# Rescheduling of the differential-attention phase: lambda scalars computed during the feed-forward, attention steps redistributed between matmul groups, rope and normalisation work moved between engines

A Trainium2 kernel in Tile, reviewed for correctness before it was run.

## The reference

~~~python
import jax, jax.numpy as jnp
from jax import lax
import numpy as np
D_MODEL = 1024
BATCH = 1
SEQ = 256
DEPTH = 1
CHUNK = 64
SG_BLOCK = 128
A_WIDTH = 1024
A_GROUPS = 8
A_GROUP_DIM = A_WIDTH // A_GROUPS
B_WIDTH = 1024
B_GROUPS = 8
CONV_WIDTH = 3
D_FF = 4 * D_MODEL
N_BRANCHES = 2
EPS = 1e-6
IN_COLS = 2 * A_WIDTH + 3 * B_WIDTH + N_BRANCHES * D_MODEL
def rmsnorm(x, g):
    xf = x.astype(jnp.float32)
    y = xf * lax.rsqrt(jnp.mean(xf * xf, axis=-1, keepdims=True) + EPS)
    return (y * g.astype(jnp.float32)).astype(x.dtype)
def chunk_mask():
    c = jnp.arange(SG_BLOCK) // CHUNK
    return c[None, :] <= c[:, None]
def spatial_gating(u, v, w_s, b_s):
    bsz, s, _ = v.shape
    vb = v.reshape(bsz, s // SG_BLOCK, SG_BLOCK, A_GROUPS, A_GROUP_DIM)
    w = jnp.where(chunk_mask()[None], w_s, jnp.zeros_like(w_s))
    mixed = jnp.einsum('gij,bnjgc->bnigc', w, vb) + b_s.T[None, None, :, :, None]
    return u * mixed.reshape(bsz, s, A_WIDTH)
def causal_dwconv(z, w):
    s = z.shape[1]
    zp = jnp.pad(z, ((0, 0), (CONV_WIDTH - 1, 0), (0, 0)))
    y = w[0] * zp[:, 0:s]
    for k in range(1, CONV_WIDTH):
        y = y + w[k] * zp[:, k:k + s]
    return y
def first_inputs(seed: int = 0) -> dict:
    key = jax.random.key(seed)
    ks = jax.random.split(key, 16)
    f32 = jnp.float32
    nrm = lambda k, shape, scale: jax.random.normal(k, shape, f32) * scale
    return {
        "x": nrm(ks[0], (BATCH, SEQ, D_MODEL), 1.0),
        "norm_mix_g": 1.0 + nrm(ks[1], (DEPTH, D_MODEL), 0.1),
        "w_in": nrm(ks[2], (DEPTH, D_MODEL, IN_COLS), D_MODEL ** -0.5),
        "b_gate": nrm(ks[3], (DEPTH, N_BRANCHES * D_MODEL), 0.01),
        "norm_v_g": 1.0 + nrm(ks[4], (DEPTH, A_WIDTH), 0.1),
        "w_s": nrm(ks[5], (DEPTH, A_GROUPS, SG_BLOCK, SG_BLOCK), SG_BLOCK ** -0.5),
        "b_s": 1.0 + nrm(ks[6], (DEPTH, A_GROUPS, SG_BLOCK), 0.1),
        "conv_w": nrm(ks[7], (DEPTH, CONV_WIDTH, B_WIDTH), CONV_WIDTH ** -0.5),
        "w_proj_a": nrm(ks[8], (DEPTH, A_WIDTH, D_MODEL), A_WIDTH ** -0.5),
        "w_proj_b": nrm(ks[9], (DEPTH, B_WIDTH, D_MODEL), B_WIDTH ** -0.5),
        "w_out": nrm(ks[10], (DEPTH, D_MODEL, D_MODEL), D_MODEL ** -0.5),
        "norm_ff_g": 1.0 + nrm(ks[11], (DEPTH, D_MODEL), 0.1),
        "w_ff1": nrm(ks[12], (DEPTH, D_MODEL, D_FF), D_MODEL ** -0.5),
        "w_ff2": nrm(ks[13], (DEPTH, D_FF, D_MODEL), D_FF ** -0.5),
        "norm_final_g": 1.0 + nrm(ks[14], (D_MODEL,), 0.1),
    }
def first_block(x, norm_mix_g, w_in, b_gate, norm_v_g, w_s, b_s, conv_w, w_proj_a, w_proj_b,
              w_out, norm_ff_g, w_ff1, w_ff2, norm_final_g):
    split_at = [A_WIDTH, 2 * A_WIDTH, 2 * A_WIDTH + B_WIDTH, 2 * A_WIDTH + 2 * B_WIDTH,
                2 * A_WIDTH + 3 * B_WIDTH, 2 * A_WIDTH + 3 * B_WIDTH + D_MODEL]
    for l in range(DEPTH):
        h = rmsnorm(x, norm_mix_g[l])
        proj = jnp.einsum('bsd,dc->bsc', h, w_in[l])
        u, v, bg, cg, xs, ga, gb = jnp.split(proj, split_at, axis=-1)
        ga = ga + b_gate[l, :D_MODEL]
        gb = gb + b_gate[l, D_MODEL:]
        u = jax.nn.gelu(u, approximate=False)
        v = rmsnorm(jax.nn.gelu(v, approximate=False), norm_v_g[l])
        a = spatial_gating(u, v, w_s[l], b_s[l])
        c = bg * causal_dwconv(cg * xs, conv_w[l])
        m = (jax.nn.sigmoid(ga) * jnp.einsum('bsc,cd->bsd', a, w_proj_a[l])
             + jax.nn.sigmoid(gb) * jnp.einsum('bsc,cd->bsd', c, w_proj_b[l]))
        x = x + jnp.einsum('bsd,de->bse', m, w_out[l])
        hf = rmsnorm(x, norm_ff_g[l])
        z = jax.nn.relu(jnp.einsum('bsd,df->bsf', hf, w_ff1[l]))
        x = x + jnp.einsum('bsf,fd->bsd', z * z, w_ff2[l])
    return rmsnorm(x, norm_final_g)
DEPTH_2 = 2
Q_BLOCK = 128
ROPE_THETA = 500000.0
NORM_EPS = 1e-6
N_MIXERS = 2
DA_HEADS = 8
DA_HEAD_DIM = D_MODEL // (2 * DA_HEADS)
DA_ROT = DA_HEAD_DIM // 4
MLA_HEADS = 16
MLA_Q_RANK = 384
MLA_KV_RANK = 256
MLA_NOPE = 64
MLA_ROPE = 32
MLA_V = 64
FFN_HIDDEN = 2816
N_DA_LAYERS = (DEPTH_2 + N_MIXERS - 1) // N_MIXERS
N_MLA_LAYERS = DEPTH_2 // N_MIXERS
def rms_norm(x, g):
    xf = x.astype(jnp.float32)
    y = xf * lax.rsqrt(jnp.mean(xf * xf, axis=-1, keepdims=True) + NORM_EPS)
    return (y * g.astype(jnp.float32)).astype(x.dtype)
def rope_tables(seq_len, rot_dim):
    inv = ROPE_THETA ** (-jnp.arange(0, rot_dim, 2, dtype=jnp.float32) / rot_dim)
    ang = jnp.arange(seq_len, dtype=jnp.float32)[:, None] * inv[None, :]
    return jnp.cos(ang), jnp.sin(ang)
def apply_rope(x, cos, sin):
    shape = (x.shape[1],) + (1,) * (x.ndim - 3) + (cos.shape[-1],)
    c = cos.reshape(shape).astype(x.dtype)
    s = sin.reshape(shape).astype(x.dtype)
    x1, x2 = jnp.split(x, 2, axis=-1)
    return jnp.concatenate([x1 * c - x2 * s, x2 * c + x1 * s], axis=-1)
def chunk_mask_2(blk, seq_len):
    q_pos = blk * Q_BLOCK + jnp.arange(Q_BLOCK)
    k_pos = jnp.arange(seq_len)
    return (k_pos[None, :] // CHUNK) <= (q_pos[:, None] // CHUNK)
def to_blocks(t):
    b, s = t.shape[0], t.shape[1]
    return jnp.moveaxis(t.reshape((b, s // Q_BLOCK, Q_BLOCK) + t.shape[2:]), 1, 0)
def from_blocks(t):
    t = jnp.moveaxis(t, 0, 1)
    return t.reshape((t.shape[0], t.shape[1] * t.shape[2]) + t.shape[3:])
def masked_softmax(s, mask):
    s = jnp.where(mask, s, jnp.finfo(jnp.float32).min)
    return jax.nn.softmax(s, axis=-1)
def diff_attention(h, w_qkv, lq1, lk1, lq2, lk2, subln_g, w_o, lambda_init, cos, sin):
    b, s, _ = h.shape
    qkv = h @ w_qkv
    q, k, v = jnp.split(qkv, 3, axis=-1)
    q = q.reshape(b, s, DA_HEADS, 2, DA_HEAD_DIM)
    k = k.reshape(b, s, DA_HEADS, 2, DA_HEAD_DIM)
    v = v.reshape(b, s, DA_HEADS, 2 * DA_HEAD_DIM)
    q = jnp.concatenate([apply_rope(q[..., :DA_ROT], cos, sin), q[..., DA_ROT:]], axis=-1)
    k = jnp.concatenate([apply_rope(k[..., :DA_ROT], cos, sin), k[..., DA_ROT:]], axis=-1)
    lam = (jnp.exp(jnp.sum(lq1.astype(jnp.float32) * lk1.astype(jnp.float32)))
           - jnp.exp(jnp.sum(lq2.astype(jnp.float32) * lk2.astype(jnp.float32)))
           + lambda_init)
    scale = DA_HEAD_DIM ** -0.5
    def block(args):
        qb, blk = args
        sc = jnp.einsum('bqhcd,bkhcd->bhcqk', qb, k).astype(jnp.float32) * scale
        p = masked_softmax(sc, chunk_mask_2(blk, s)[None, None, None])
        a = p[:, :, 0] - lam * p[:, :, 1]
        return jnp.einsum('bhqk,bkhe->bqhe', a.astype(v.dtype), v)
    nb = s // Q_BLOCK
    o = from_blocks(lax.map(block, (to_blocks(q), jnp.arange(nb))))
    o = rms_norm(o, subln_g) * (1.0 - lambda_init)
    return o.reshape(b, s, D_MODEL) @ w_o
def mla_attention(h, w_in, q_norm_g, kv_norm_g, w_uq, w_ukv, w_o, cos, sin):
    b, s, _ = h.shape
    proj = h @ w_in
    c_q = rms_norm(proj[..., :MLA_Q_RANK], q_norm_g)
    c_kv = rms_norm(proj[..., MLA_Q_RANK:MLA_Q_RANK + MLA_KV_RANK], kv_norm_g)
    k_pe = apply_rope(proj[..., MLA_Q_RANK + MLA_KV_RANK:], cos, sin)
    q = (c_q @ w_uq).reshape(b, s, MLA_HEADS, MLA_NOPE + MLA_ROPE)
    q_nope = q[..., :MLA_NOPE]
    q_pe = apply_rope(q[..., MLA_NOPE:], cos, sin)
    kv = (c_kv @ w_ukv).reshape(b, s, MLA_HEADS, MLA_NOPE + MLA_V)
    k_nope = kv[..., :MLA_NOPE]
    v = kv[..., MLA_NOPE:]
    scale = (MLA_NOPE + MLA_ROPE) ** -0.5
    def block(args):
        qn, qp, blk = args
        sc = (jnp.einsum('bqhd,bkhd->bhqk', qn, k_nope)
              + jnp.einsum('bqhr,bkr->bhqk', qp, k_pe)).astype(jnp.float32) * scale
        p = masked_softmax(sc, chunk_mask_2(blk, s)[None, None])
        return jnp.einsum('bhqk,bkhe->bqhe', p.astype(v.dtype), v)
    nb = s // Q_BLOCK
    o = from_blocks(lax.map(block, (to_blocks(q_nope), to_blocks(q_pe), jnp.arange(nb))))
    return o.reshape(b, s, MLA_HEADS * MLA_V) @ w_o
def conv_ffn(h, w_up, conv_w, conv_b, w_down):
    u = h @ w_up
    c = lax.conv_general_dilated(
        u, conv_w[:, None, :].astype(u.dtype), window_strides=(1,),
        padding=[(CONV_WIDTH - 1, 0)], dimension_numbers=('NWC', 'WIO', 'NWC'),
        feature_group_count=u.shape[-1]) + conv_b
    g, val = jnp.split(c, 2, axis=-1)
    return (jax.nn.silu(g) * val) @ w_down
def second_inputs(seed: int = 0) -> dict:
    key = jax.random.key(seed)
    ks = jax.random.split(key, 24)
    f32 = jnp.float32
    def nrm(k, shape, scale):
        return jax.random.normal(k, shape, f32) * scale
    def gain(k, shape):
        return 1.0 + 0.01 * jax.random.normal(k, shape, f32)
    mla_in = MLA_Q_RANK + MLA_KV_RANK + MLA_ROPE
    return {
        "x": jax.random.normal(ks[0], (BATCH, SEQ, D_MODEL), f32),
        "attn_norm_g": gain(ks[1], (DEPTH_2, D_MODEL)),
        "ffn_norm_g": gain(ks[2], (DEPTH_2, D_MODEL)),
        "da_w_qkv": nrm(ks[3], (N_DA_LAYERS, D_MODEL, 3 * D_MODEL), D_MODEL ** -0.5),
        "da_lam_q1": nrm(ks[4], (N_DA_LAYERS, DA_HEAD_DIM), 0.1),
        "da_lam_k1": nrm(ks[5], (N_DA_LAYERS, DA_HEAD_DIM), 0.1),
        "da_lam_q2": nrm(ks[6], (N_DA_LAYERS, DA_HEAD_DIM), 0.1),
        "da_lam_k2": nrm(ks[7], (N_DA_LAYERS, DA_HEAD_DIM), 0.1),
        "da_subln_g": gain(ks[8], (N_DA_LAYERS, 2 * DA_HEAD_DIM)),
        "da_w_o": nrm(ks[9], (N_DA_LAYERS, D_MODEL, D_MODEL), D_MODEL ** -0.5),
        "mla_w_in": nrm(ks[10], (N_MLA_LAYERS, D_MODEL, mla_in), D_MODEL ** -0.5),
        "mla_q_norm_g": gain(ks[11], (N_MLA_LAYERS, MLA_Q_RANK)),
        "mla_kv_norm_g": gain(ks[12], (N_MLA_LAYERS, MLA_KV_RANK)),
        "mla_w_uq": nrm(ks[13], (N_MLA_LAYERS, MLA_Q_RANK, MLA_HEADS * (MLA_NOPE + MLA_ROPE)), MLA_Q_RANK ** -0.5),
        "mla_w_ukv": nrm(ks[14], (N_MLA_LAYERS, MLA_KV_RANK, MLA_HEADS * (MLA_NOPE + MLA_V)), MLA_KV_RANK ** -0.5),
        "mla_w_o": nrm(ks[15], (N_MLA_LAYERS, MLA_HEADS * MLA_V, D_MODEL), (MLA_HEADS * MLA_V) ** -0.5),
        "ffn_w_up": nrm(ks[16], (DEPTH_2, D_MODEL, 2 * FFN_HIDDEN), D_MODEL ** -0.5),
        "ffn_conv_w": nrm(ks[17], (DEPTH_2, CONV_WIDTH, 2 * FFN_HIDDEN), CONV_WIDTH ** -0.5),
        "ffn_conv_b": nrm(ks[18], (DEPTH_2, 2 * FFN_HIDDEN), 0.01),
        "ffn_w_down": nrm(ks[19], (DEPTH_2, FFN_HIDDEN, D_MODEL), FFN_HIDDEN ** -0.5),
        "final_norm_g": gain(ks[20], (D_MODEL,)),
    }
def second_block(x, attn_norm_g, ffn_norm_g, da_w_qkv, da_lam_q1, da_lam_k1, da_lam_q2, da_lam_k2,
              da_subln_g, da_w_o, mla_w_in, mla_q_norm_g, mla_kv_norm_g, mla_w_uq, mla_w_ukv,
              mla_w_o, ffn_w_up, ffn_conv_w, ffn_conv_b, ffn_w_down, final_norm_g):
    s = x.shape[1]
    cos_da, sin_da = rope_tables(s, DA_ROT)
    cos_mla, sin_mla = rope_tables(s, MLA_ROPE)
    for i in range(DEPTH_2):
        h = rms_norm(x, attn_norm_g[i])
        j = i // N_MIXERS
        if i % N_MIXERS == 0:
            lambda_init = 0.8 - 0.6 * float(np.exp(-0.3 * i))
            x = x + diff_attention(h, da_w_qkv[j], da_lam_q1[j], da_lam_k1[j], da_lam_q2[j],
                                   da_lam_k2[j], da_subln_g[j], da_w_o[j], lambda_init,
                                   cos_da, sin_da)
        else:
            x = x + mla_attention(h, mla_w_in[j], mla_q_norm_g[j], mla_kv_norm_g[j],
                                  mla_w_uq[j], mla_w_ukv[j], mla_w_o[j], cos_mla, sin_mla)
        h = rms_norm(x, ffn_norm_g[i])
        x = x + conv_ffn(h, ffn_w_up[i], ffn_conv_w[i], ffn_conv_b[i], ffn_w_down[i])
    return rms_norm(x, final_norm_g)
def setup_inputs(seed=0):
    out = dict(first_inputs(seed))
    for name, value in second_inputs(seed + 1).items():
        if name != "x":
            out[name + "_2"] = value
    return out
def reference(
    x, norm_mix_g, w_in, b_gate, norm_v_g, w_s, b_s, conv_w, w_proj_a, w_proj_b, w_out,
    norm_ff_g, w_ff1, w_ff2, norm_final_g, attn_norm_g_2, ffn_norm_g_2, da_w_qkv_2, da_lam_q1_2,
    da_lam_k1_2, da_lam_q2_2, da_lam_k2_2, da_subln_g_2, da_w_o_2, mla_w_in_2, mla_q_norm_g_2,
    mla_kv_norm_g_2, mla_w_uq_2, mla_w_ukv_2, mla_w_o_2, ffn_w_up_2, ffn_conv_w_2, ffn_conv_b_2,
    ffn_w_down_2, final_norm_g_2,
):
    x = first_block(
        x, norm_mix_g, w_in, b_gate, norm_v_g, w_s, b_s, conv_w, w_proj_a, w_proj_b, w_out,
        norm_ff_g, w_ff1, w_ff2, norm_final_g,
    )
    return second_block(
        x, attn_norm_g_2, ffn_norm_g_2, da_w_qkv_2, da_lam_q1_2, da_lam_k1_2, da_lam_q2_2,
        da_lam_k2_2, da_subln_g_2, da_w_o_2, mla_w_in_2, mla_q_norm_g_2, mla_kv_norm_g_2,
        mla_w_uq_2, mla_w_ukv_2, mla_w_o_2, ffn_w_up_2, ffn_conv_w_2, ffn_conv_b_2,
        ffn_w_down_2, final_norm_g_2,
    )
_drawn_inputs = setup_inputs
def setup_inputs(seed=0):
    import zlib
    import numpy as np
    out = dict(_drawn_inputs(seed))
    spreads = {}
    factors = {'b_gate': 8.0,
     'attn_norm_g_2': 5.714,
     'ffn_norm_g_2': 7.228,
     'da_lam_q1_2': 8.0,
     'da_lam_k1_2': 3.233,
     'da_lam_q2_2': 2.768,
     'da_subln_g_2': 7.923,
     'mla_q_norm_g_2': 25.026,
     'mla_kv_norm_g_2': 30.852,
     'ffn_conv_b_2': 6.789,
     'final_norm_g_2': 32.211}
    for name, (base, spread) in spreads.items():
        noise = np.random.default_rng([zlib.crc32(name.encode()), seed]).standard_normal(out[name].shape)
        drawn = base * np.exp(spread * noise) if base else spread * noise
        out[name] = __import__('jax').numpy.asarray(drawn.astype(out[name].dtype))
    for name, factor in factors.items():
        out[name] = (out[name] * factor).astype(out[name].dtype)
    return out
~~~

## The kernel before

This version passed the check below.

Parts that the change does not touch are left out, as marked.

~~~python
from collections import deque
from contextlib import ExitStack
import numpy as np
import concourse.bass as bass
import concourse.tile as tile
from concourse import mybir
from concourse._compat import with_exitstack
F32 = mybir.dt.float32
F32R = mybir.dt.float32r
AF = mybir.ActivationFunctionType
ALU = mybir.AluOpType
AX = mybir.AxisListType
P = 128
T = 256
D = 1024
KD = D // P
EPS = 1e-6
CONV = 3
FF_T = 32
HID_T = 22
HID = HID_T * P
DA_SCALE = 64 ** -0.5
MLA_SCALE = 96 ** -0.5
LAMBDA_INIT = 0.8 - 0.6 * float(np.exp(-0.3 * 0))
WARM = 11
NEG = float(np.finfo(np.float32).min)
_PAR = [
# ... lines 28 to 36 left out
PAR_N = _n
# ... lines 38 to 66 left out
class Builder:
    AHEAD = 3
    UNIT_BUFS = 7
    RAW_BUFS = 6
    RAW_AHEAD = 5
    def __init__(self, ctx, tc, a):
# ... lines 73 to 75 left out
        self.const = ent(tc.tile_pool(name="const", bufs=1))
        self.rawp = ent(tc.tile_pool(name="raw", bufs=self.RAW_BUFS))
        self.unitp = ent(tc.tile_pool(name="unit", bufs=self.UNIT_BUFS))
        self.act = ent(tc.tile_pool(name="act", bufs=1))
        self.ps = ent(tc.tile_pool(name="ps", bufs=1, space=bass.MemoryType.PSUM))
# ... lines 81 to 84 left out
    def t(self, shape, tag, bufs, dt=F32):
        return self.act.tile(shape, dt, tag=tag, bufs=bufs, name=self.name(tag))
# ... lines 87 to 92 left out
    def mm_bank(self):
        return self.ps.tile([P, 2, T], F32, tag="mm", bufs=4, name=self.name("mm"))
    def at_bank(self):
        return self.ps.tile([P, 2, T], F32, tag="at", bufs=4, name=self.name("at"))
    def par(self, name, i=0):
        c = PAR_AT[name] + i
        return self.par_sb[:, c:c + 1]
# ... lines 100 to 108 left out
    def run(self):
# ... lines 110 to 122 left out
        def load_to(i):
            while done["raw"] <= min(i, len(raws) - 1):
                r = raws[done["raw"]]
                r.tile = self.rawp.tile([P, 1024], F32, tag="raw", name=self.name("raw"))
# ... lines 127 to 132 left out
        def split_to(i):
            while done["split"] <= min(i, len(order) - 1):
# ... lines 135 to 137 left out
                hi = self.unitp.tile([P, 1024], F32R, tag="hi", name=self.name("hi"))
                lo = self.unitp.tile([P, 1024], F32R, tag="lo", name=self.name("lo"))
# ... lines 140 to 155 left out
    def mm3(self, out, wh, wl, xh, xl, start, stop):
        self.mm(out, wh, xh, start, False)
        self.mm(out, wh, xl, False, False)
        self.mm(out, wl, xh, False, stop)
    def cols(self, banks, u, n, kk, stride, xh, xl, first, last, tiles=None):
        for c in tiles if tiles is not None else range(n):
            o = kk * stride + c * P
            self.mm3(banks[c // 2][:, c % 2, :], u.hi[:, o:o + P], u.lo[:, o:o + P], xh, xl,
                     first and c % 2 == 0, last)
    def pulse(self):
        ps = self.at_bank().rearrange("p a t -> p (a t)")
        for i in range(4):
            self.nc.tensor.transpose(ps[:, i * P:(i + 1) * P], self.x[:, i, 0:P], self.ident)
    def group(self, units, banks, ncol, xh, xl, nk=KD, between=None, bank=None):
        per = nk // len(units)
        for k in range(nk):
# ... lines 172 to 178 left out
            for f in (between or {}).get(k, ()):
                self.step(f)
    def rows(self, units, banks, ks, first, last, xh, xl, final=None):
        bank = self.row_bank
        if final is None:
# ... lines 184 to 190 left out
        for pr in range(4):
# ... lines 192 to 198 left out
            self.step(fn, *units)
    def norm_in(self, gain, second=None):
        self.xh = self.b8(F32R)
        self.xl = self.b8(F32R)
# ... lines 203 to 205 left out
    def square_sum(self, pr, acc, sq):
# ... lines 207 to 209 left out
        return acc
    def norm_pair(self, pr, squares=True):
        nc = self.nc
        for k in (2 * pr, 2 * pr + 1):
# ... lines 214 to 221 left out
    def norm_squares(self, pr):
# ... lines 223 to 237 left out
        if pr == 3:
            for s in (self.ss, self.ssb) if self.second else (self.ss,):
                nc.gpsimd.tensor_tensor(s[:, 0, :], s[:, 0, :], s[:, 1, :], op=ALU.add)
    def sum_by_token(self, ss):
        ps = self.at_bank()
        for b in range(2):
            self.nc.tensor.matmul(ps[:, 0, b:b + 1], ss[:, b * P:(b + 1) * P], self.ones[:, 0:1],
                                  start=True, stop=True)
        return ps[:, 0, 0:2]
    def mean_sq(self, ss, n):
        ms = self.t([P, 2], "tiny", 16)
        self.nc.vector.tensor_scalar(ms, self.sum_by_token(ss), 1.0 / n, EPS, op0=ALU.mult,
# ... lines 250 to 260 left out
    def bcast(self, d, tag="rbc"):
# ... lines 262 to 266 left out
        return out
    def over2(self, ap):
        return ap.unsqueeze(1).to_broadcast([P, 2, T])
    def scaled(self, bank, r):
        o = self.t2()
        self.nc.vector.tensor_tensor(o, bank, self.over2(r), op=ALU.mult)
        return o
    def halves(self, src, hi, lo, eng=None):
        self.nc.scalar.copy(hi, src)
        (eng or self.nc.vector).tensor_tensor(lo, src, hi.bitcast(F32), op=ALU.subtract)
    def residual(self, pr, bank):
        xp = self.x[:, 2 * pr:2 * pr + 2, :]
        self.nc.vector.tensor_tensor(xp, bank, xp, op=ALU.add)
    def preload(self, func):
        self.nc.scalar.activation(self.t([P, 8], "pre", 2), self.mhalf, func)
    def setup(self):
        nc, a = self.nc, self.a
        self.xg = self.const.tile([P, 8 + 8 * T], F32, name="xg")
        self.x = self.xg[:, 8:].rearrange("p (k t) -> p k t", t=T)
        self.ones = self.const.tile([P, P], F32, name="ones")
        self.mhalf = self.const.tile([P, 8], F32, name="mhalf")
# ... lines 288 to 293 left out
        self.par_sb = self.const.tile([P, PAR_N], F32, name="par")
        self.ident = self.const.tile([P, P], F32, name="ident")
        self.wsT = self.b4([8, P])
        self.bs = self.b4([8, P])
        self.da_tab = self.const.tile([P, 2, T], F32, name="da_tab")
        self.kp_tab = self.const.tile([P, 2, T], F32, name="kp_tab")
# ... lines 300 to 307 left out
        self.gg = self.const.tile([P, 8], F32, name="gg")
    def first_norm(self, pr):
        if pr == 0:
            self.norm_in(lambda k: self.xg[:, k:k + 1])
        self.norm_pair(pr, False)
    def stats(self, out, n=D, ss=None):
        def one():
            out["rt"] = self.rsqrt(self.mean_sq((ss or (lambda: self.ss[:, 0, :]))(), n))
            out["d"] = self.diag(out["rt"])
        def two():
            out["r"] = self.bcast(out["d"])
        return one, two
    def token_group(self, units, banks, nk, xh, xl, first=None, between=None):
        per = nk // len(units)
        for k in range(nk):
# ... lines 323 to 336 left out
    def mixer(self):
# ... lines 338 to 345 left out
        vb = [[], []]
        def v_evac(h):
            if h == 0:
                bufs["v"] = self.t([P, 2, D], "b8", 7)
# ... lines 350 to 367 left out
        N = lambda pr: lambda: self.first_norm(pr)
# ... lines 369 to 449 left out
        for h in range(2):
            sg = {}
            for s in range(2):
                bk = []
                self.group(g[10 + 2 * s + h], bk, 4, xh, xl)
                def s_evac(s=s, bk=bk, h=h, sg=sg):
                    sg[s] = self.b4([4, T])
                    for i in range(2):
# ... lines 458 to 464 left out
            self.group(wa[4 * h:4 * h + 4], pa, 4,
                       lambda k: bufs["ah"][:, k, :], lambda k: bufs["al"][:, k, :])
            self.group(wb[4 * h:4 * h + 4], pb, 4,
                       lambda k: bufs["ch"][:, k, :], lambda k: bufs["cl"][:, k, :])
            def m_evac(h=h, pa=pa, pb=pb, sg=sg):
                m[h] = (self.b4([4, T], F32R), self.b4([4, T], F32R))
                for i in range(2):
# ... lines 472 to 474 left out
                    nc.vector.tensor_tensor(t_, pb[i], sg[1][:, sl, :], op=ALU.mult)
                    nc.vector.tensor_tensor(t, t, t_, op=ALU.add)
                    self.halves(t, m[h][0][:, sl, :], m[h][1][:, sl, :])
            self.step(m_evac)
        wo = self.weights(a["w_out"], 2048, 2)
        ob = []
        mh, ml = lambda k: m[k // 4][0][:, k % 4, :], lambda k: m[k // 4][1][:, k % 4, :]
        self.row_bank = self.at_bank
        self.rows(wo[:5], ob, range(5), 0, 7, mh, ml)
        def final(pr, bank):
            if pr == 0:
                self.norm_in(lambda k: self.par("g_ff", k))
            self.residual(pr, bank)
            self.norm_pair(pr)
        self.rows(wo[5:], ob, range(5, 8), 0, 7, mh, ml, final)
    def conv(self, y, z, name, k, n, bias):
        nc = self.nc
        w = [self.par(name, i * n + k) for i in range(3)]
        if bias is None:
            nc.scalar.activation(y, z, AF.Copy, scale=w[2])
        else:
            nc.scalar.activation(y, z, AF.Identity, scale=w[2], bias=bias)
        for d in (1, 2):
            nc.vector.scalar_tensor_tensor(out=y[:, d:], in0=z[:, :T - d], scalar=w[2 - d],
                                           in1=y[:, d:], op0=ALU.mult, op1=ALU.add)
    def ff(self):
        nc, a = self.nc, self.a
# ... lines 502 to 504 left out
        st, z, fb, ob = {}, {}, [[] for _ in range(8)], []
        one, two = self.stats(st)
        def z_evac(g):
            z[g] = (self.b4([4, T], F32R), self.b4([4, T], F32R))
            for i in range(2):
# ... lines 510 to 512 left out
                nc.vector.scalar_tensor_tensor(out=q, in0=t, scalar=0.0, in1=t, op0=ALU.max,
                                               op1=ALU.mult)
                self.halves(q, z[g][0][:, sl, :], z[g][1][:, sl, :], nc.gpsimd if g else None)
        zh, zl = lambda k: z[k // 4][0][:, k % 4, :], lambda k: z[k // 4][1][:, k % 4, :]
        def final(pr, bank):
            if pr == 0:
                self.norm_in(lambda k: self.gg[:, k:k + 1], lambda k: self.par("g_fin", k))
                p = PAR_AT
                nc.vector.tensor_tensor(self.gg, self.par_sb[:, p["g_fin"]:p["g_fin"] + 8],
                                        self.par_sb[:, p["g_attn0"]:p["g_attn0"] + 8], op=ALU.mult)
            self.residual(pr, bank)
            self.norm_pair(pr)
        def second(g):
            ks = range(4 * g, 4 * g + 4)
            self.row_bank = self.at_bank
            if g < 7:
                self.rows(w2[4 * g:4 * g + 4], ob, ks, 0, FF_T - 1, zh, zl)
            else:
                self.rows(w2[4 * g:4 * g + 4], ob, ks, 0, FF_T - 1, zh, zl, final)
        for g in range(8):
            if g == 1:
                self.step(one)
            self.group(w1[4 * g:4 * g + 4], fb[g], 4, xh, xl,
                       between={3: (two, lambda: z_evac(0)), 4: (self.pulse,), 5: (self.pulse,)}
                       if g == 1 else None)
            if g:
                self.step(lambda g=g: z_evac(g))
                second(g - 1)
        second(7)
    def diff_attention(self):
        nc, a = self.nc, self.a
        wv = self.weights(a["da_v"], 2048, 2)
        wqk = self.weights(a["da_qk"], 2048, 2)
        xh, xl = lambda k: self.xh[:, k, :], lambda k: self.xl[:, k, :]
        st, bufs = {}, {}
        def one():
            ma = self.mean_sq(self.ss[:, 0, :], D)
            mb = self.at_bank()
            for b in range(2):
                nc.tensor.matmul(mb[:, 0, b:b + 1], self.ssb[:, 0, b * P:(b + 1) * P],
                                 self.ones[:, 0:1], start=True, stop=True)
            r = self.rsqrt(ma)
            q = self.t([P, 2], "tiny", 16)
            nc.vector.tensor_tensor(q, r, r, op=ALU.mult)
            nc.vector.tensor_tensor(q, mb[:, 0, 0:2], q, op=ALU.mult)
            nc.vector.tensor_scalar(q, q, 1.0 / D, EPS, op0=ALU.mult, op1=ALU.add)
            rb = self.rsqrt(q)
            rt = self.t([P, 2], "tiny", 16)
            nc.vector.tensor_tensor(rt, r, rb, op=ALU.mult)
            st["rt"] = rt
            st["d"] = (self.diag(r), self.diag(rt))
            lam = self.par_sb[:64, PAR_AT["lam"]:PAR_AT["lam"] + 4].rearrange("p (a b) -> p a b", b=2)
            pr = self.t([64, 2], "lamp", 1)
            nc.vector.tensor_tensor(pr, lam[:, :, 0], lam[:, :, 1], op=ALU.mult)
            ps = self.at_bank()
            nc.tensor.matmul(ps[:, 0, 0:2], self.ones[:64, :], pr, start=True, stop=True)
            e = self.t([P, 2], "lame", 1)
            nc.scalar.activation(e, ps[:, 0, 0:2], AF.Exp)
            nl = self.const.tile([P, 1], F32, name="neg_lam")
            nc.vector.tensor_tensor(nl, e[:, 1:2], e[:, 0:1], op=ALU.subtract)
            nc.vector.tensor_scalar(nl, nl, -LAMBDA_INIT, None, op0=ALU.add)
            st["nl"] = nl
            gs = self.const.tile([P, 1], F32, name="g_sub")
            nc.vector.tensor_scalar(gs, self.par("g_sub"), 1.0 - LAMBDA_INIT, None, op0=ALU.mult)
            st["gs"] = gs
        def two():
            rx = self.bcast(st["d"][0])
            st["r"] = self.bcast(st["d"][1])
            st["rx"] = rx
            st["cs"] = self.t2()
            nc.gpsimd.tensor_tensor(st["cs"], self.da_tab, self.over2(st["r"]), op=ALU.mult)
        def normed():
            for pr in range(4):
                xp = self.x[:, 2 * pr:2 * pr + 2, :]
                for j in range(2):
                    nc.scalar.activation(xp[:, j, :], xp[:, j, :], AF.Copy,
                                         scale=self.par("g_fin", 2 * pr + j))
                nc.gpsimd.tensor_tensor(xp, xp, self.over2(st["rx"]), op=ALU.mult)
        vb = [[], []]
        def v_evac(h):
            if h == 0:
                bufs["v"] = self.t([P, 2, D], "b8", 7)
                bufs["oh"], bufs["ol"] = self.b8(F32R), self.b8(F32R)
            for b in range(2):
                nc.scalar.activation(bufs["v"][:, b, h * 512:(h + 1) * 512],
                                     vb[h][b].rearrange("p a t -> p (a t)"), AF.Copy,
                                     scale=st["rt"][:, b:b + 1])
        self.token_group(wv[:4], vb[0], KD, xh, xl)
        self.step(one)
        mask = [i + 8 if i < 8 else i - 8 if i < 16 else i for i in range(32)]
        qk, pp, inv, aT, ot = {}, {}, {}, {}, {}
        def qk_evac(p, bk):
            qk[p] = [self.rope(bk[i], st["cs"][:, 0, :], st["cs"][:, 1, :], mask) for i in range(2)]
        def scores(n):
            q, k = qk[n // 2]
            h = n % 2
            e = self.b4([2, 384])
            mx, nm, sm = (self.t([P, 2, 2], t, 4) for t in ("mx", "nm", "sm"))
            bk = []
            for c in range(2):
                o = slice(64 * c, 64 * c + 64)
                b = self.at_bank()
                ps = b.rearrange("p a t -> p (a t)")
                nc.tensor.matmul(ps[:, 0:P], q[o, h, 0:P], k[o, h, 0:P], start=True, stop=True)
                nc.tensor.matmul(ps[:, P:384], q[o, h, P:T], k[o, h, :], start=True, stop=True)
                nc.vector.memset(b[0:64, :, 64:128], NEG)
                bk.append(ps)
            blocks = (slice(0, P), slice(P, 384))
            for c in range(2):
                for i, sl in enumerate(blocks):
                    nc.vector.tensor_reduce(mx[:, i, c:c + 1], bk[c][:, sl], axis=AX.X, op=ALU.max,
                                            negate=True)
            nc.vector.tensor_scalar(nm, mx, DA_SCALE, None, op0=ALU.mult)
            for c in range(2):
                for i, sl in enumerate(blocks):
                    nc.scalar.activation(e[:, c, sl], bk[c][:, sl], AF.Exp, scale=DA_SCALE,
                                         bias=nm[:, i, c:c + 1], accum_out=sm[:, i, c:c + 1])
            rs = self.t([P, 2, 2], "rs", 8)
            nc.vector.reciprocal(rs, sm)
            ra = self.t([P, 2], "ra", 4)
            nc.vector.scalar_tensor_tensor(out=ra, in0=sm[:, :, 0], scalar=st["nl"],
                                           in1=rs[:, :, 1], op0=ALU.mult, op1=ALU.mult)
            for i, sl in enumerate(blocks):
                nc.vector.scalar_tensor_tensor(
                    out=e[:, 0, sl], in0=e[:, 1, sl], scalar=ra[:, i:i + 1], in1=e[:, 0, sl],
                    op0=ALU.mult, op1=ALU.add)
            inv[n] = rs
            pp[n] = e
        def trans(p):
            aT[p] = []
            for h in range(2):
                ps = self.at_bank().rearrange("p a t -> p (a t)")
                for i in range(3):
                    nc.tensor.transpose(ps[:, i * P:(i + 1) * P], pp[2 * p + h][:, 0, i * P:(i + 1) * P],
                                        self.ident)
                t = self.t([P, 384], "t2", 10)
                nc.scalar.copy(t, ps[:, 0:384])
                aT[p].append(t)
        def values(p):
            ps = self.at_bank()
            o4 = ps.rearrange("p h (b e) -> p h b e", b=2)
            for h in range(2):
                c = slice((2 * p + h) * P, (2 * p + h + 1) * P)
                v, t = bufs["v"], aT[p][h]
                nc.tensor.matmul(o4[:, h, 0, :], t[:, 0:P], v[:, 0, c], start=True, stop=True)
                nc.tensor.matmul(o4[:, h, 1, :], t[:, P:2 * P], v[:, 0, c], start=True, stop=False)
                nc.tensor.matmul(o4[:, h, 1, :], t[:, 2 * P:3 * P], v[:, 1, c], start=False, stop=True)
            s = self.t([P, 4], "so", 8)
            j = self.t2()
# ... lines 662 to 669 left out
                nc.vector.tensor_tensor(q[:, 2 * h:2 * h + 2], i0, i0, op=ALU.mult)
            nc.vector.tensor_tensor(s, s, q, op=ALU.mult)
            nc.vector.tensor_scalar(s, s, 1.0 / P, EPS, op0=ALU.mult, op1=ALU.add)
            r = self.rsqrt(s, 4)
            for h in range(2):
                rh = r[:, 2 * h:2 * h + 2]
                nc.vector.tensor_tensor(rh, rh, inv[2 * p + h][:, :, 0], op=ALU.mult)
            o = self.t2()
            for h in range(2):
                for b in range(2):
                    nc.scalar.activation(o.rearrange("p h (b e) -> p h b e", b=2)[:, h, b, :],
                                         o4[:, h, b, :], AF.Copy,
                                         scale=r[:, 2 * h + b:2 * h + b + 1])
            ot[p] = o
        def out_t(p):
            ps = self.at_bank()
            for h in range(2):
                for b in range(2):
                    nc.tensor.transpose(ps[:, h, b * P:(b + 1) * P], ot[p][:, h, b * P:(b + 1) * P],
                                        self.ident)
            sl = slice(2 * p, 2 * p + 2)
            nc.scalar.activation(bufs["oh"][:, sl, :], ps, AF.Copy, scale=st["gs"])
            nc.vector.scalar_tensor_tensor(out=bufs["ol"][:, sl, :], in0=ps, scalar=st["gs"],
                                           in1=bufs["oh"][:, sl, :].bitcast(F32),
                                           op0=ALU.mult, op1=ALU.subtract)
        L = lambda f, p: (lambda: f(p))
        for p in range(4):
            bt = {}
            if p == 0:
                bt[2] = (two, lambda: v_evac(0))
                bt[6] = (normed,)
            if p >= 1:
                bt[4] = (L(scores, 2 * p - 2),)
                bt[5] = (L(scores, 2 * p - 1),)
            if p >= 2:
                bt[3] = (L(trans, p - 2),)
                bt[6] = (L(values, p - 2),)
                bt[7] = (L(out_t, p - 2),)
            bk = []
            self.group(wqk[4 * p:4 * p + 4], bk, 4, xh, xl, between=bt)
            self.step(lambda p=p, bk=bk: qk_evac(p, bk))
        self.token_group(wv[4:], vb[1], KD, xh, xl,
                         between={0: (L(trans, 2),), 2: (L(scores, 6),), 4: (L(scores, 7),)})
        self.step(lambda: v_evac(1))
        wo = self.weights(a["da_w_o"], 2048, 2)
        oh, ol = lambda k: bufs["oh"][:, k, :], lambda k: bufs["ol"][:, k, :]
        ob = []
        self.row_bank = self.mm_bank
        def row(k):
            self.rows(wo[k:k + 1], ob, (k,), 0, 7, oh, ol)
        row(0)
        self.step(L(values, 2))
        row(1)
        self.step(L(trans, 3))
        row(2)
        self.step(L(out_t, 2))
        self.step(L(values, 3))
        row(3)
        row(4)
        self.step(L(out_t, 3))
        row(5)
        def final(pr, bank):
            if pr == 0:
                self.norm_in(lambda k: self.par("g_ffn0", k))
            self.residual(pr, bank)
            self.norm_pair(pr)
        self.rows(wo[6:8], ob, (6, 7), 0, 7, oh, ol, final)
    def rope(self, bank, c, s, mask):
        nc = self.nc
        o = self.t2()
        sw = self.t2()
        cc = c if len(c.shape) == 3 else self.over2(c)
        ss = s if len(s.shape) == 3 else self.over2(s)
        nc.vector.stream_shuffle(sw, bank, mask)
        nc.vector.tensor_tensor(o, bank, cc, op=ALU.mult)
        nc.gpsimd.tensor_tensor(sw, sw, ss, op=ALU.mult)
        nc.vector.tensor_tensor(o, o, sw, op=ALU.add)
        return o
    def conv_ffn(self, i, final=None):
        nc, a = self.nc, self.a
        wu = self.weights(a[f"ffn_up{i}"], 2048, 2)
        wd = self.weights(a[f"ffn_down{i}"], 2048, 2)
        xh, xl = lambda k: self.xh[:, k, :], lambda k: self.xl[:, k, :]
        st, h, ub, ob = {}, {}, [[] for _ in range(11)], []
        one, two = self.stats(st)
        def evac(g):
            hb = self.b4([2, 2, T], F32R)
            h[g] = (hb[:, 0], hb[:, 1])
            y = []
            for s in range(2):
                z = self.scaled(ub[g][s], st["r"])
                o = self.t2()
                for j in range(2):
                    k = HID_T * s + 2 * g + j
                    self.conv(o[:, j, :], z[:, j, :], f"conv{i}", k, 44, self.par(f"cb{i}", k))
                if s == 0:
                    nc.scalar.activation(o, o, AF.Silu)
                y.append(o)
            nc.gpsimd.tensor_tensor(y[0], y[0], y[1], op=ALU.mult)
            self.halves(y[0], h[g][0], h[g][1])
        hh, hl = lambda k: h[k // 2][0][:, k % 2, :], lambda k: h[k // 2][1][:, k % 2, :]
        def down(g):
            units, ks = wd[2 * g:2 * g + 2], (2 * g, 2 * g + 1)
            if final:
                self.row_bank = self.at_bank
                self.rows(units, ob, ks, 0, HID_T - 1, hh, hl, final if g == 10 else None)
            else:
                self.last_rows(units, ob, ks, hh, hl)
        for g in range(11):
            if g == 1:
                self.step(one)
            bt = {}
            if g == 1:
                bt[3] = (two, lambda: evac(0))
                if not final:
                    for k in range(4):
                        bt[4 + k] = (lambda k=k: self.turn_x(k // 2, k % 2),)
                else:
                    bt[4] = bt[5] = (self.pulse,)
            self.group(wu[4 * g:4 * g + 4], ub[g], 4, xh, xl, between=bt)
            if g:
                self.step(lambda g=g: evac(g))
# ... lines 792 to 795 left out
    def turn_x(self, b, c):
        nc = self.nc
        if b == 0 and c == 0:
# ... lines 799 to 801 left out
            self.last_sq = self.t([P, 2, 3], "lsq", 1)
        ps = self.at_bank().rearrange("p a t -> p (a t)")
        for i in range(4):
            nc.tensor.transpose(ps[:, i * P:(i + 1) * P],
                                self.x[:, 4 * c + i, b * P:(b + 1) * P], self.ident)
        o = b * D + c * 512
        nc.scalar.copy(self.xt[:, o:o + 512], ps)
    def last_rows(self, units, banks, ks, xh, xl):
        def add(b, c, u, k, j):
            h, l = xh(k)[:, b * P:(b + 1) * P], xl(k)[:, b * P:(b + 1) * P]
            o = banks[2 * b + c].rearrange("p a t -> p (a t)")[:, j * T:(j + 1) * T]
            cs = slice(c * 512 + j * T, c * 512 + (j + 1) * T)
            self.mm(o, h, u.hi[:, cs], k == 0 and j == 0, False)
            self.mm(o, h, u.lo[:, cs], False, False)
            self.mm(o, l, u.hi[:, cs], False, k == HID_T - 1)
        def fn():
            if not banks:
# ... lines 819 to 835 left out
        self.step(fn, *units)
    def last_sum(self, b, c, bank, o, n, i):
        nc = self.nc
        y = self.xt[:, b * D + c * 512 + o:b * D + c * 512 + o + n]
# ... lines 840 to 861 left out
    def mla(self):
# ... lines 863 to 869 left out
        st, skv, sq_, bufs = {}, {}, {}, {}
        one, two = self.stats(st)
        swap = [(i + 16) % 32 for i in range(32)]
        w_v[1].eng = nc.gpsimd
        kvb, cqb = [], []
        def tables():
            ml = self.b4([2, 2, T])
            nc.sync.dma_start(out=ml, in_=a["ml_tab"])
            self.ml_c, self.ml_s = ml[:, 0], ml[:, 1]
            bufs["v"] = self.t([P, 2, D], "b8", 7)
            bufs["ke"], bufs["ko"] = self.b8(), self.b8()
            bufs["oh"], bufs["ol"] = self.b8(F32R), self.b8(F32R)
            nc.gpsimd.memset(bufs["ke"][96:128, :, :], 0.0)
            nc.gpsimd.memset(bufs["ko"][0:32, :, :], 0.0)
        def squares(key, banks, n):
            ss = self.t([P, T], "ssl", 2)
            for k in range(n):
                q = ss if k == 0 else self.t([P, T], "z1", 4)
                nc.scalar.activation(q, banks[k // 2][:, k % 2, :], AF.Square)
                if k:
                    nc.vector.tensor_tensor(ss, ss, q, op=ALU.add)
            bufs[key] = ss
        def latent_r(key, n):
            ps = self.sum_by_token(bufs[key])
            q = self.t([P, 2], "tiny", 16)
            nc.vector.tensor_tensor(q, st["rt"], st["rt"], op=ALU.mult)
            nc.vector.tensor_tensor(q, ps, q, op=ALU.mult)
            nc.vector.tensor_scalar(q, q, 1.0 / n, EPS, op0=ALU.mult, op1=ALU.add)
            r = self.t([P, 2], "tiny", 16)
            nc.vector.tensor_tensor(r, self.rsqrt(q), st["rt"], op=ALU.mult)
            return r
        def latent(key, src, n, gain):
            hi, lo = self.b4([n, T], F32R), self.b4([n, T], F32R)
            for k in range(n):
                nc.scalar.activation(hi[:, k, :], src(k), AF.Copy, scale=self.par(gain, k))
                nc.vector.scalar_tensor_tensor(
                    out=lo[:, k, :], in0=src(k), scalar=self.par(gain, k),
                    in1=hi[:, k, :].bitcast(F32), op0=ALU.mult, op1=ALU.subtract)
            bufs[key + "h"], bufs[key + "l"] = hi, lo
        def kv1():
            skv["d"] = self.diag(latent_r("kvs", 256))
        def kv2():
            r = self.bcast(skv["d"])
            z = self.t2()
            nc.vector.tensor_tensor(z, kvb[0], self.over2(r), op=ALU.mult)
            latent("kv", lambda k: z[:, k, :], 2, "g_ckv")
        def cq1():
            r = latent_r("cqs", 384)
            nc.vector.tensor_scalar(r, r, MLA_SCALE, None, op0=ALU.mult)
            st["qs"] = r
        def k_rope():
            z, s = self.t([P, T], "z1", 4), self.t([P, T], "z1", 4)
            nc.vector.tensor_tensor(z, kvb[1][:, 0, :], st["r"], op=ALU.mult)
            nc.vector.stream_shuffle(s, z, swap)
            nc.vector.tensor_tensor(z, z, self.kp_tab[:, 0, :], op=ALU.mult)
            nc.vector.tensor_tensor(s, s, self.kp_tab[:, 1, :], op=ALU.mult)
            nc.vector.tensor_tensor(z, z, s, op=ALU.add)
            bufs["kpe"] = z
        def k_spread():
            z = bufs["kpe"]
            for key, o in (("ke", 64), ("ko", 32)):
                nc.scalar.copy(bufs[key][o:o + 32, :, :],
                               z[o:o + 32, :].unsqueeze(1).to_broadcast([32, 8, T]))
        ch, cl = lambda k: bufs["cqh"][:, k, :], lambda k: bufs["cql"][:, k, :]
        qb, q, pp, pT = {}, {}, {}, {}
        def q_group(p):
            qb[p] = []
            self.group(w_uq[p:p + 1], qb[p], 2, ch, cl, nk=3, bank=self.at_bank)
        def q_evac(p):
            q[p] = self.rope(qb[p][0], self.ml_c, self.ml_s, swap)
        kh, kl = lambda k: bufs["kvh"][:, k, :], lambda k: bufs["kvl"][:, k, :]
        vb, kb = [[], []], [[], []]
        def v_evac(h):
            for b in range(2):
                nc.scalar.copy(bufs["v"][:, b, h * 512:(h + 1) * 512],
                               vb[h][b].rearrange("p a t -> p (a t)"))
        def k_evac(h):
            for i in range(2):
                sl = slice(4 * h + 2 * i, 4 * h + 2 * i + 2)
                for key, o in (("ke", 0), ("ko", 64)):
                    nc.scalar.copy(bufs[key][o:o + 64, sl, :], kb[h][i][o:o + 64])
        self.step(tables)
        self.group(w_ckv, kvb, 3, xh, xl)
        self.step(one)
        self.group(w_cq, cqb, 3, xh, xl,
                   between={0: (lambda: squares("kvs", kvb, 2),), 2: (kv1,), 3: (two,), 5: (kv2,)})
        self.step(lambda: squares("cqs", cqb, 3))
        self.step(lambda: latent("cq", lambda k: cqb[k // 2][:, k % 2, :], 3, "g_cq"))
        self.group(w_k[0:1], kb[0], 4, kh, kl, nk=2)
        self.step(cq1)
        self.step(lambda: k_evac(0))
# ... lines 961 to 963 left out
        self.step(lambda: q_evac(0))
        self.group(w_k[1:2], kb[1], 4, kh, kl, nk=2)
        q_group(1)
        self.step(lambda: q_evac(1))
        self.step(lambda: k_evac(1))
        def v_group(h):
            self.token_group(w_v[h:h + 1], vb[h], 2, kh, kl)
            self.step(lambda: v_evac(h))
        def scores(p):
            pp[p] = []
            for h in range(2):
                k = bufs["ko" if h else "ke"][:, p, :]
                b = self.at_bank()
                ps = b.rearrange("p a t -> p (a t)")
                nc.tensor.matmul(ps[:, 0:P], q[p][:, h, 0:P], k[:, 0:P], start=True, stop=True)
                nc.tensor.matmul(ps[:, P:384], q[p][:, h, P:T], k, start=True, stop=True)
                mx = self.t([P, 2], "mx2", 4)
                nc.vector.memset(b[0:64, :, 64:128], NEG)
                nc.vector.tensor_reduce(mx[:, 0:1], ps[:, 0:P], axis=AX.X, op=ALU.max, negate=True)
                nc.vector.tensor_reduce(mx[:, 1:2], ps[:, P:384], axis=AX.X, op=ALU.max, negate=True)
                nm = self.t([P, 2], "nm2", 4)
                nc.vector.tensor_tensor(nm, mx, st["qs"], op=ALU.mult)
                e = self.t([P, 384], "t2", 10)
                sm = self.t([P, 2], "sm2", 4)
                for i, sl in ((0, slice(0, P)), (1, slice(P, 384))):
                    nc.scalar.activation(e[:, sl], ps[:, sl], AF.Exp, scale=st["qs"][:, i:i + 1],
                                         bias=nm[:, i:i + 1], accum_out=sm[:, i:i + 1])
                rs = self.t([P, 2], "rs2", 4)
                nc.vector.reciprocal(rs, sm)
                for i, sl in ((0, slice(0, P)), (1, slice(P, 384))):
                    nc.vector.tensor_scalar(e[:, sl], e[:, sl], rs[:, i:i + 1], None, op0=ALU.mult)
                pp[p].append(e)
        def trans(p):
            pT[p] = []
            for h in range(2):
                ps = self.at_bank().rearrange("p a t -> p (a t)")
                for i in range(3):
                    nc.tensor.transpose(ps[:, i * P:(i + 1) * P], pp[p][h][:, i * P:(i + 1) * P],
                                        self.ident)
                t = self.t([P, 384], "t2", 10)
                nc.scalar.copy(t, ps[:, 0:384])
                pT[p].append(t)
        def values(p):
            ps = self.at_bank()
            for h in range(2):
                c = slice((2 * p + h) * 64, (2 * p + h + 1) * 64)
                o = ps[64 * h:64 * h + 64, 0, :]
                self.mm(o, bufs["v"][:, 0, c], pT[p][h][:, 0:T], True, False)
                self.mm(o[:, P:T], bufs["v"][:, 1, c], pT[p][h][:, T:384], False, True)
            hi, lo = bufs["oh"][:, p, :], bufs["ol"][:, p, :]
# ... lines 1014 to 1019 left out
        L = lambda f, p: self.step(lambda: f(p))
# ... lines 1021 to 1028 left out
        for p in range(3, 10):
# ... lines 1030 to 1037 left out
            L(values, p - 2)
        def final(pr, bank):
            if pr == 0:
                self.norm_in(lambda k: self.par("g_ffn1", k))
# ... lines 1042 to 1044 left out
    def build(self):
# ... lines 1046 to 1048 left out
        self.diff_attention()
        def mid(pr, bank):
            if pr == 0:
                self.norm_in(lambda k: self.par("g_attn1", k))
# ... lines 1053 to 1058 left out
@with_exitstack
def tile_kernel(ctx: ExitStack, tc: tile.TileContext, a):
    Builder(ctx, tc, a).build()
def _cols(w, groups, kper):
# ... lines 1063 to 1143 left out
def kernel(**inputs):
# ... lines 1145 to 1148 left out
    a = {n: nc.dram_tensor(f"in_{n}", v.shape, mybir.dt.from_np(v.dtype), kind="ExternalInput").ap()
         for n, v in arrays.items()}
    a["out"] = nc.dram_tensor("out_0", (2, P, D), F32, kind="ExternalOutput").ap()
# ... lines 1152 to 1156 left out
~~~

## The change

The change shortens the critical path at the start of differential attention. The lambda and sub-norm scalars depend only on parameters, so they move into a method that runs during the preceding feed-forward, and a dummy Exp takes the table switch early. The normalisation of `x` is cut into four pieces, and scores, transposes, values and output transposes are spread over the QK and V groups by one table, `at`. The rope product and the cos/sin scaling in this phase run on VectorE instead of GpSimd, while the MLA rope keeps GpSimd.

~~~diff
--- before.py
+++ after.py
@@ -534,12 +534,30 @@
                 self.step(one)
             self.group(w1[4 * g:4 * g + 4], fb[g], 4, xh, xl,
                        between={3: (two, lambda: z_evac(0)), 4: (self.pulse,), 5: (self.pulse,)}
                        if g == 1 else None)
+            if g == 2:
+                self.step(self.lambdas)
             if g:
                 self.step(lambda g=g: z_evac(g))
                 second(g - 1)
         second(7)
+    def lambdas(self):
+        nc = self.nc
+        lam = self.par_sb[:64, PAR_AT["lam"]:PAR_AT["lam"] + 4].rearrange("p (a b) -> p a b", b=2)
+        pr = self.t([64, 2], "lamp", 1)
+        nc.vector.tensor_tensor(pr, lam[:, :, 0], lam[:, :, 1], op=ALU.mult)
+        ps = self.at_bank()
+        nc.tensor.matmul(ps[:, 0, 0:2], self.ones[:64, :], pr, start=True, stop=True)
+        e = self.t([P, 2], "lame", 1)
+        nc.scalar.activation(e, ps[:, 0, 0:2], AF.Exp)
+        nl = self.const.tile([P, 1], F32, name="neg_lam")
+        nc.vector.tensor_tensor(nl, e[:, 1:2], e[:, 0:1], op=ALU.subtract)
+        nc.vector.tensor_scalar(nl, nl, -LAMBDA_INIT, None, op0=ALU.add)
+        self.neg_lam = nl
+        gs = self.const.tile([P, 1], F32, name="g_sub")
+        nc.vector.tensor_scalar(gs, self.par("g_sub"), 1.0 - LAMBDA_INIT, None, op0=ALU.mult)
+        self.g_sub = gs
     def diff_attention(self):
         nc, a = self.nc, self.a
         wv = self.weights(a["da_v"], 2048, 2)
         wqk = self.weights(a["da_qk"], 2048, 2)
@@ -560,35 +578,21 @@
             rt = self.t([P, 2], "tiny", 16)
             nc.vector.tensor_tensor(rt, r, rb, op=ALU.mult)
             st["rt"] = rt
             st["d"] = (self.diag(r), self.diag(rt))
-            lam = self.par_sb[:64, PAR_AT["lam"]:PAR_AT["lam"] + 4].rearrange("p (a b) -> p a b", b=2)
-            pr = self.t([64, 2], "lamp", 1)
-            nc.vector.tensor_tensor(pr, lam[:, :, 0], lam[:, :, 1], op=ALU.mult)
-            ps = self.at_bank()
-            nc.tensor.matmul(ps[:, 0, 0:2], self.ones[:64, :], pr, start=True, stop=True)
-            e = self.t([P, 2], "lame", 1)
-            nc.scalar.activation(e, ps[:, 0, 0:2], AF.Exp)
-            nl = self.const.tile([P, 1], F32, name="neg_lam")
-            nc.vector.tensor_tensor(nl, e[:, 1:2], e[:, 0:1], op=ALU.subtract)
-            nc.vector.tensor_scalar(nl, nl, -LAMBDA_INIT, None, op0=ALU.add)
-            st["nl"] = nl
-            gs = self.const.tile([P, 1], F32, name="g_sub")
-            nc.vector.tensor_scalar(gs, self.par("g_sub"), 1.0 - LAMBDA_INIT, None, op0=ALU.mult)
-            st["gs"] = gs
+            nc.scalar.activation(self.t([P, 2], "pre2", 2), rt, AF.Exp, scale=0.0)
         def two():
             rx = self.bcast(st["d"][0])
             st["r"] = self.bcast(st["d"][1])
             st["rx"] = rx
             st["cs"] = self.t2()
-            nc.gpsimd.tensor_tensor(st["cs"], self.da_tab, self.over2(st["r"]), op=ALU.mult)
-        def normed():
-            for pr in range(4):
-                xp = self.x[:, 2 * pr:2 * pr + 2, :]
-                for j in range(2):
-                    nc.scalar.activation(xp[:, j, :], xp[:, j, :], AF.Copy,
-                                         scale=self.par("g_fin", 2 * pr + j))
-                nc.gpsimd.tensor_tensor(xp, xp, self.over2(st["rx"]), op=ALU.mult)
+            nc.vector.tensor_tensor(st["cs"], self.da_tab, self.over2(st["r"]), op=ALU.mult)
+        def normed(pr):
+            xp = self.x[:, 2 * pr:2 * pr + 2, :]
+            for j in range(2):
+                nc.scalar.activation(xp[:, j, :], xp[:, j, :], AF.Copy,
+                                     scale=self.par("g_fin", 2 * pr + j))
+            nc.gpsimd.tensor_tensor(xp, xp, self.over2(st["rx"]), op=ALU.mult)
         vb = [[], []]
         def v_evac(h):
             if h == 0:
                 bufs["v"] = self.t([P, 2, D], "b8", 7)
@@ -596,14 +600,13 @@
             for b in range(2):
                 nc.scalar.activation(bufs["v"][:, b, h * 512:(h + 1) * 512],
                                      vb[h][b].rearrange("p a t -> p (a t)"), AF.Copy,
                                      scale=st["rt"][:, b:b + 1])
-        self.token_group(wv[:4], vb[0], KD, xh, xl)
-        self.step(one)
+        self.token_group(wv[:4], vb[0], KD, xh, xl, between={7: (one,)})
         mask = [i + 8 if i < 8 else i - 8 if i < 16 else i for i in range(32)]
         qk, pp, inv, aT, ot = {}, {}, {}, {}, {}
         def qk_evac(p, bk):
-            qk[p] = [self.rope(bk[i], st["cs"][:, 0, :], st["cs"][:, 1, :], mask) for i in range(2)]
+            qk[p] = [self.rope(bk[i], st["cs"][:, 0, :], st["cs"][:, 1, :], mask, nc.vector) for i in range(2)]
         def scores(n):
             q, k = qk[n // 2]
             h = n % 2
             e = self.b4([2, 384])
@@ -629,9 +632,9 @@
                                          bias=nm[:, i, c:c + 1], accum_out=sm[:, i, c:c + 1])
             rs = self.t([P, 2, 2], "rs", 8)
             nc.vector.reciprocal(rs, sm)
             ra = self.t([P, 2], "ra", 4)
-            nc.vector.scalar_tensor_tensor(out=ra, in0=sm[:, :, 0], scalar=st["nl"],
+            nc.vector.scalar_tensor_tensor(out=ra, in0=sm[:, :, 0], scalar=self.neg_lam,
                                            in1=rs[:, :, 1], op0=ALU.mult, op1=ALU.mult)
             for i, sl in enumerate(blocks):
                 nc.vector.scalar_tensor_tensor(
                     out=e[:, 0, sl], in0=e[:, 1, sl], scalar=ra[:, i:i + 1], in1=e[:, 0, sl],
@@ -687,30 +690,27 @@
                 for b in range(2):
                     nc.tensor.transpose(ps[:, h, b * P:(b + 1) * P], ot[p][:, h, b * P:(b + 1) * P],
                                         self.ident)
             sl = slice(2 * p, 2 * p + 2)
-            nc.scalar.activation(bufs["oh"][:, sl, :], ps, AF.Copy, scale=st["gs"])
-            nc.vector.scalar_tensor_tensor(out=bufs["ol"][:, sl, :], in0=ps, scalar=st["gs"],
+            nc.scalar.activation(bufs["oh"][:, sl, :], ps, AF.Copy, scale=self.g_sub)
+            nc.vector.scalar_tensor_tensor(out=bufs["ol"][:, sl, :], in0=ps, scalar=self.g_sub,
                                            in1=bufs["oh"][:, sl, :].bitcast(F32),
                                            op0=ALU.mult, op1=ALU.subtract)
         L = lambda f, p: (lambda: f(p))
+        at = {
+            0: {3: (lambda: v_evac(0),), 4: (two,)},
+            1: {1: (L(normed, 0),), 3: (L(normed, 1),), 6: (L(scores, 0),), 7: (L(scores, 1),)},
+            2: {1: (L(normed, 2),), 3: (L(normed, 3),), 4: (L(trans, 0),), 6: (L(scores, 2),),
+                7: (L(scores, 3),)},
+            3: {1: (L(values, 0),), 4: (L(trans, 1),), 6: (L(scores, 4),), 7: (L(scores, 5),)},
+            4: {1: (L(values, 1),), 2: (L(out_t, 0),), 4: (L(trans, 2),), 5: (L(scores, 6),),
+                6: (L(scores, 7),)},
+        }
         for p in range(4):
-            bt = {}
-            if p == 0:
-                bt[2] = (two, lambda: v_evac(0))
-                bt[6] = (normed,)
-            if p >= 1:
-                bt[4] = (L(scores, 2 * p - 2),)
-                bt[5] = (L(scores, 2 * p - 1),)
-            if p >= 2:
-                bt[3] = (L(trans, p - 2),)
-                bt[6] = (L(values, p - 2),)
-                bt[7] = (L(out_t, p - 2),)
             bk = []
-            self.group(wqk[4 * p:4 * p + 4], bk, 4, xh, xl, between=bt)
+            self.group(wqk[4 * p:4 * p + 4], bk, 4, xh, xl, between=at[p])
             self.step(lambda p=p, bk=bk: qk_evac(p, bk))
-        self.token_group(wv[4:], vb[1], KD, xh, xl,
-                         between={0: (L(trans, 2),), 2: (L(scores, 6),), 4: (L(scores, 7),)})
+        self.token_group(wv[4:], vb[1], KD, xh, xl, between=at[4])
         self.step(lambda: v_evac(1))
         wo = self.weights(a["da_w_o"], 2048, 2)
         oh, ol = lambda k: bufs["oh"][:, k, :], lambda k: bufs["ol"][:, k, :]
         ob = []
@@ -718,8 +718,9 @@
         def row(k):
             self.rows(wo[k:k + 1], ob, (k,), 0, 7, oh, ol)
         row(0)
         self.step(L(values, 2))
+        self.step(L(out_t, 1))
         row(1)
         self.step(L(trans, 3))
         row(2)
         self.step(L(out_t, 2))
@@ -733,17 +734,17 @@
                 self.norm_in(lambda k: self.par("g_ffn0", k))
             self.residual(pr, bank)
             self.norm_pair(pr)
         self.rows(wo[6:8], ob, (6, 7), 0, 7, oh, ol, final)
-    def rope(self, bank, c, s, mask):
+    def rope(self, bank, c, s, mask, eng):
         nc = self.nc
         o = self.t2()
         sw = self.t2()
         cc = c if len(c.shape) == 3 else self.over2(c)
         ss = s if len(s.shape) == 3 else self.over2(s)
         nc.vector.stream_shuffle(sw, bank, mask)
         nc.vector.tensor_tensor(o, bank, cc, op=ALU.mult)
-        nc.gpsimd.tensor_tensor(sw, sw, ss, op=ALU.mult)
+        eng.tensor_tensor(sw, sw, ss, op=ALU.mult)
         nc.vector.tensor_tensor(o, o, sw, op=ALU.add)
         return o
     def conv_ffn(self, i, final=None):
         nc, a = self.nc, self.a
@@ -935,9 +936,9 @@
         def q_group(p):
             qb[p] = []
             self.group(w_uq[p:p + 1], qb[p], 2, ch, cl, nk=3, bank=self.at_bank)
         def q_evac(p):
-            q[p] = self.rope(qb[p][0], self.ml_c, self.ml_s, swap)
+            q[p] = self.rope(qb[p][0], self.ml_c, self.ml_s, swap, nc.gpsimd)
         kh, kl = lambda k: bufs["kvh"][:, k, :], lambda k: bufs["kvl"][:, k, :]
         vb, kb = [[], []], [[], []]
         def v_evac(h):
             for b in range(2):
~~~

## The check

The check is the build for the chip, then a run in the instruction-level simulator with its race detector on. The run must end, and the outputs must be finite and agree with the reference within bounds. The ways it can end:

A. it passes
B. a data race: two accesses to the same memory (SBUF, PSUM or DRAM) that nothing orders, a PSUM bank conflict among them
C. a semaphore race: a wait that different increments can meet, or an increment or clear that is not ordered with a wait and can change what the wait sees
D. deadlock or hang: instructions wait on each other for ever, whether the build finds the cycle, the simulator stops, or the run times out
E. NaN or inf turns up in an output or on the way
F. wrong values: finite, but they differ from the reference by more than the check allows
G. a read of memory that was never written or still holds another tile's data, or an access out of bounds
H. the build refuses the kernel: no space, an operand or instruction that the hardware rules do not allow, or a check of the builder such as low-precision accumulation
I. the chip stops the program with an error

## The review, before the run

**Least trusted: the PSUM bank in `lambdas`.** PSUM holds eight 2 KiB banks per partition (Trainium skill, PSUM page), split into four `mm` and four `at`.

- In `ff`, `second(0)` runs at g=1 with `self.row_bank = self.at_bank`. Its output is 1024 rows by 256 tokens of fp32, so `ob` takes all four `at` banks.
- `ob` accumulates from k=0 to `FF_T - 1` and is freed only in `final` of `second(7)`.
- `if g == 2: self.step(self.lambdas)` asks for a fifth `at` tile in between. The existing users in `ff` (`one`, `two`, `pulse`) all come before `second(0)`.
- Executed strictly in code order, this would be a deadlock. The slot is taken at the first write, though, and other ready work may pass the blocked matmul.
- For a cycle, something before the release of `ob` would have to need lambda's results or a later `at` tile. `z_evac(2..7)`, `second(1..7)` and the visible part of `final` request no `at` tile. `neg_lam` is first read in `scores(0)`.
- The other tiles, `lamp`, `lame`, `neg_lam` and `g_sub`, are in tags that no other visible code uses, so the blocked chain stalls no shared tag.
- The matmul therefore slips to the end of `ff`, when `final` frees a bank, and the first `at` tiles of attention follow it. Time may be lost, but no cycle appears.

**Other PSUM use.**
- `mm`: `vb[0]` (2) plus group 0 (2) make four. `v_evac(0)` at group 0, k=3 frees two before group 1. `qk_evac(p)` and `v_evac(1)` free the rest before `row(0)` takes four.
- `at` inside attention: `scores` holds two. `trans` takes two, `values` one and `out_t` one. None is held across steps.

**Producer before consumer, step by step.**
- `one` runs after V k=7, `v_evac(0)` uses only `st["rt"]`, and `two` at k=4 makes `cs` before `qk_evac(0)`.
- `scores(0..7)` each follow their `qk_evac`. `trans(0..3)` follow both of their scores.
- `values(0)` and `values(1)` run before `v_evac(1)`. They read V columns 0:256 and 256:512, and `v_evac(0)` wrote 0:512. `values(2)` comes after `v_evac(1)`.
- `out_t(0)` is in the V group, ahead of `row(0)`. `out_t(1)` is ahead of `row(1)`, and `row(2)` is the first to need it. `out_t(2)` precedes `row(4)`, and `out_t(3)` precedes rows 6 and 7.
- All four `normed(pr)` are done by group 2, k=3, long before `residual` adds to `x`. `xh`/`xl` were produced earlier, and the in-place scaling is a tracked dependency.

**Slots.**
- `t2` (10): the worst point is `qk_evac(3)`, with `cs`, `ot[0]`, two `aT[1]` and four rope tiles, eight in all.
- `b4`: at most two `e` tiles live, as before.
- `rs` (8): at most four `inv` live.
- - `b8`: `v`, `oh`, `ol`, the current `xh`/`xl` and the next pair are seven tiles for seven slots, and not all are live at once, as before.
- `rx` lives longer, but no other broadcast is requested in this phase after `two`.

**Operands and names.** Both visible `rope` callers pass `eng`. `st["nl"]` and `st["gs"]` are replaced in every visible use. All `between` keys are at most 7. The in-place `sw` multiply has identical input and output patterns, and both SBUF inputs start at partition 0. The Exp with `scale=0.0` reads the initialised `rt` and writes a tile that nobody reads, like `preload`. The tag `pre2` adds two tiny slots; only an SBUF already full to the byte would refuse it.

**Numerics.** The formulas are unchanged. Moving fp32 products from GpSimd to VectorE, and splitting `normed`, leave the values equal to within rounding. `neg_lam` keeps its sign and `LAMBDA_INIT`.

**Races.** All ordering is derived from tile accesses, no manual semaphore is added, and the PSUM accesses keep their tracked order.

Chances: A 72%, B 2%, C 1%, D 18%, E 1%, F 2%, G 1%, H 3%, I 0%.

Forecast: A

## The result

The version passed the check. It also gave the right result on a Trainium2 chip.

## Why

**The `at` bank in `lambdas`.** The `at` tag has four one-bank slots.
- In code order `second(0)` comes first, at g=1. It sets `self.row_bank = self.at_bank`, and `residual(pr, bank)` over four pairs shows that its output is four `[P, 2, T]` banks, which is the whole tag.
- `lambdas` comes next, at g=2, and asks for a fifth `at` tile.
- The consumer that frees the four banks, `final` in `second(7)`, comes last.

So the lambda matmul is the waiter, and its holders' release lies later in the code. That would be a cycle only if something up to that release needed the lambda results or a later `at` tile.

The visible lines show no such need. The groups write `mm` tiles, `z_evac` writes `b4` tiles and `second` adds to `ob`. `neg_lam` is first read in `scores(0)`, and `g_sub` in `out_t(0)`. Each of `lamp`, `lame`, `neg_lam` and `g_sub` has a slot of its own, so the waiting chain blocks no shared tag. Tile gives a slot at first write and may move other ready work ahead, so the feed-forward can finish and release a bank. The build and the run ended, which agrees with this.

A small slip would have closed the cycle: a `z_evac(g)` with g from 2 to 7 that scaled `z[g]` by a value made from `neg_lam`, since every bank of `ob` needs every `z[g]` (not run).

**The redistributed steps.** The table `at` keeps each producer ahead of its consumer.
- `one` is at `between={7: (one,)}` of the V group, before `v_evac(0)` needs `st["rt"]`. `two` is in group 0, before `qk_evac(0)` needs `st["cs"]` and before `normed` needs `st["rx"]`.
- `values(0)` and `values(1)` read V columns 0 to 511, which `v_evac(0)` wrote. `values(2)` stands after `self.step(lambda: v_evac(1))`. Placed inside the V group it would read columns of `bufs["v"]` not yet written (not run).
- The added `self.step(L(out_t, 1))` stands before `row(1)`. `row(2)` is the first to read `bufs["oh"][:, 2, :]`. Without the added line, that row would read unwritten data (not run).

**`normed` in pieces.** Each of the four calls scales its own pair of `x` in place exactly once, and the last is in group 2. `residual` adds to `x` only in the last `rows` of the phase. A missing or repeated pair would give finite wrong values (not run).

**Slots.**
- `e` in `b4`: each `trans(p)` is placed before the next pair of `scores`, so two tiles are live at most.
- `rs`: four of eight are live, because `values(p)` releases two before the next two are written.
- `t2`: at `qk_evac(3)` it holds `cs`, `ot[0]`, two `aT[1]` and four rope tiles, eight of ten.
- `mm`: `vb[0]` and group 0 fill the four banks, and `v_evac(0)` in group 0 frees two before group 1.

**Engines and numerics.** Moving `cs` and the rope product to VectorE keeps the formula. The in-place `sw` product reads and writes the same pattern. The dummy Exp reads an initialised `rt` with `scale=0.0`, and its result is not read. Both visible `rope` callers pass the new argument.

**Not settled.** The schedule is not printed, so when the lambda matmul actually ran is inferred. The bodies of `rows`, `token_group`, `run` and `bcast` are partly left out. No timing is shown, so a gain in speed is not shown either.

## On a chip

A simulator pass alone may leave open whether the early Exp and the later activations each find their table loaded: the Trainium skill, page "ScalarE: Activation LUTs", says that a function missing from the active set does not fault but writes a smooth wrong result, and that a pass of the compiler back end normally prevents this. The reported chip run gave the right result, which closes the question for that run; repeated runs are not shown.

## The review in hindsight

The forecast was right. The deciding step was to treat the fifth `at` tile as a possible deadlock and then look for something in between that depends on it: "For a cycle, something before the release of `ob` would have to need lambda's results or a later `at` tile." None was found, and the first reader was placed in `scores(0)`.

The step-by-step order of `values`, `out_t` and `normed` closed the other real risk, that of a step placed on the wrong side of its producer or consumer.

One sentence claims more than was shown: "The matmul therefore slips to the end of `ff`". That is an inference from slot counts and the reordering rule; no schedule was printed. It does not alter the conclusion, since only the absence of a cycle is needed.

## What to carry to other kernels

When a small computation moves into an earlier phase, count the slots of every tag it uses at its new place, above all PSUM banks held by a long accumulation. If the tag is full there, look for anything up to the release that needs its result, a later tile of that tag, or a slot that the waiting work holds in another tag. Here none was found in the visible code, and the build and the run ended. When steps are spread over groups by a table, write down for each buffer slice which step writes it and which reads it first, and confirm that each in-place step occurs exactly once.
